# A change to a kernel

A Trainium2 kernel in raw Bass. Each change is traced through the code before it is run; then its result is given, and at the end why.

## The inputs

From the reference program:

~~~python
D_MODEL = 2048
BATCH = 1
SEQ = 256
DEPTH = 1
HEAD_DIM = 64
MIX_WIDTH = D_MODEL
SWA_WIDTH = 3 * MIX_WIDTH // 8
SWA_HEADS = SWA_WIDTH // HEAD_DIM
SWA_KV_HEADS = SWA_HEADS // 3
SWA_GROUP = SWA_HEADS // SWA_KV_HEADS
WINDOW = 128
SWA_BLOCK = 128
REL_BUCKETS = 32
REL_MAX_DIST = 128
GLA_WIDTH = 3 * MIX_WIDTH // 8
GLA_HEADS = 4
GLA_DV = GLA_WIDTH // GLA_HEADS
GLA_DK = GLA_DV // 2
GLA_LOWRANK = 16
GLA_CHUNK = 64
GATE_NORMALIZER = 16.0
GATE_LOG_MIN = -1.0
SB_WIDTH = MIX_WIDTH - SWA_WIDTH - GLA_WIDTH
SB_HEADS = SB_WIDTH // HEAD_DIM
SB_BLOCK = 128
D_FF = 4 * D_MODEL
RMS_EPS = 1e-6
NEG_INF = -1e30
PROJ_SIZES = (
    SWA_WIDTH, SWA_KV_HEADS * HEAD_DIM, SWA_KV_HEADS * HEAD_DIM,
    GLA_HEADS * GLA_DK, GLA_HEADS * GLA_DK, GLA_WIDTH, GLA_WIDTH, GLA_LOWRANK,
    SB_WIDTH, SB_WIDTH, SB_WIDTH,
)
PROJ_WIDTH = sum(PROJ_SIZES)
HEAD_DIM_2 = 128
N_Q_HEADS = 8
N_KV_HEADS = 2
GQA_GROUP = N_Q_HEADS // N_KV_HEADS
ATTN_WIDTH = N_Q_HEADS * HEAD_DIM_2
def setup_inputs(seed=0):
    out = dict(first_inputs(seed))
    for name, value in second_inputs(seed + 1).items():
        if name != "x":
            out[name + "_2"] = value
    return out
def setup_inputs(seed=0):
    import zlib
    import numpy as np
    out = dict(_drawn_inputs(seed))
    spreads = {}
    factors = {'swa_sinks': 4.109,
     'gla_gate_b': 4.218,
     'gla_norm': 3.739,
     'sb_out_norm': 2.838,
     'rel_bias_table_2': 8.0,
     'b_ada_2': 2.762,
     'pre_norm_g_2': 8.0,
     'post_norm_g_2': 8.0,
     'attn_sink_2': 8.0,
     'pool_scale_2': 8.0,
     'b_merge_2': 39.248,
     'swa_out_norm': 2.961}
    for name, (base, spread) in spreads.items():
        noise = np.random.default_rng([zlib.crc32(name.encode()), seed]).standard_normal(out[name].shape)
        drawn = base * np.exp(spread * noise) if base else spread * noise
        out[name] = __import__('jax').numpy.asarray(drawn.astype(out[name].dtype))
    for name, factor in factors.items():
        out[name] = (out[name] * factor).astype(out[name].dtype)
    return out
~~~

## The kernel

This version passes the check below. Parts that the changes do not touch are left out, as marked.

~~~python
import math
from contextlib import ExitStack
import numpy as np
import concourse.bass as bass
from concourse import mybir
from concourse.alu_op_type import AluOpType as ALU
P = 128
D_MODEL = 2048
TOK = 256
NT = TOK // P
KC = D_MODEL // P
NW = 512
D_FF = 4 * D_MODEL
EPS = 1e-6
NEG = -1e30
HD = 64
SWA_HEADS, SWA_KV, SWA_GROUP, SWA_W = 12, 4, 3, 768
GLA_HEADS, GLA_DK, GLA_DV, GLA_RANK, GLA_CHUNK = 4, 96, 192, 16, 64
SB_HEADS, SB_W = 8, 512
Q_HEADS2, KV_HEADS2, HD2 = 8, 2, 128
POOL_SIZES = (2, 4, 8, 16)
PGW = 256
PAD = max(POOL_SIZES) // 2
BUCKETS = 32
WINDOW = 128
TAB = 512
BUCKET_ROWS = BUCKETS + 1
RAW, SPLIT, AHEAD = 8, 4, 3
SUB = 2
WARM_UP = (2, 3, 4)
ADA_W = 3 * D_MODEL // 4
GRP = 32
FOLD = slice(32, 32 + GRP)
ADA_ROWS = 3 * D_MODEL // P
V_MIX, V_MLP, V_PRE, V_GAIN, V_C, V_POOL, V_FIN, V_MER, V_COLS = 0, 16, 32, 48, 64, 80, 88, 104, 136
C_ID, C_TRI, C_REV, C_SUFFIX, C_STRICT, C_NEG, C_ONES, C_CHUNK = range(8)
def constants():
    a, b = np.arange(P)[:, None], np.arange(P)[None, :]
    same = (a // GLA_CHUNK) == (b // GLA_CHUNK)
    chunk = np.zeros((P, P))
    chunk[:, 0], chunk[:, 1] = np.arange(P) < GLA_CHUNK, np.arange(P) >= GLA_CHUNK
    chunk[:, FOLD] = np.arange(P)[:, None] % GRP == np.arange(GRP)[None, :]
    mats = [a == b, (a <= b) & same, (a > b) & same, a >= b, a < b,
            np.where(a < b, 0.0, NEG), np.ones((P, P)), chunk]
    mats = np.stack([np.asarray(m, np.float32) for m in mats], 1)
    def buckets(n, exact, span):
        f = np.float32
        ratio = np.log(np.maximum(n, 1).astype(f) / f(exact)).astype(f) / f(math.log(WINDOW / exact))
        large = exact + (ratio * f(span - exact)).astype(np.int32)
        return np.where(n < exact, n, np.minimum(large, span - 1))
    dist = np.arange(TAB) - (TOK - 1)
    one = np.zeros((2, BUCKET_ROWS, TAB), np.float32)
    causal = np.where((dist >= 0) & (dist < WINDOW), buckets(np.maximum(dist, 0), BUCKETS // 2, BUCKETS), BUCKETS)
    half = BUCKETS // 2
    both = np.where(-dist > 0, half, 0) + buckets(np.abs(dist), half // 2, half)
    both = np.where(np.abs(dist) <= WINDOW, both, BUCKETS)
    one[0, causal, np.arange(TAB)] = 1.0
    one[1, both, np.arange(TAB)] = 1.0
    one = np.ascontiguousarray(one.transpose(1, 0, 2))
    edge = np.ones((len(POOL_SIZES), 2, PAD), np.float32)
    for g, w in enumerate(POOL_SIZES):
        for k in range(PAD):
            edge[g, 0, k] = np.float32(w) / np.float32(min(k + w // 2, w))
            edge[g, 1, k] = np.float32(w) / np.float32(min(w // 2 + PAD - k, w))
    return mats, one, edge
SWA_END = SWA_W + 2 * SWA_KV * HD
BLR_AT = SWA_END + 2 * GLA_HEADS * GLA_DK + 2 * GLA_HEADS * GLA_DV
SB_AT = BLR_AT + GLA_RANK
TAIL_AT = SWA_END + 4 * NW
ALL = tuple(range(KC // SUB))
IN_COLS = [(0, NW), (NW, NW), (2 * NW, SWA_END - 2 * NW),
# ... lines 72 to 75 left out
O_BANK = [2, 3, 0, 1]
IN2_TURNED = [2, 4, 4, 4, 4, 4, 4, 4, 4]
SPLIT_AT = 60
H2_UNITS = [(0, 1), (1, 2), (2, 4), (4, 6), (6, 8)]
def straight_subs():
    def block(w, col, n, pairs, lhs, bank, first=True, last=True, turned=0):
        return [(w, P * SUB * p, col, n, lhs, SUB * p, bank, first and k == 0, last and k == len(pairs) - 1, turned)
                for k, p in enumerate(pairs)]
# ... lines 84 to 100 left out
STRAIGHT = straight_subs()
QUARTERS = 4
ADA_OPS = [0, 2, 4, 6, 7, 9, 11, 13, 14, 16, 18, 20, 21, 23, 25, 27, 28, 30, 32, 34, 35, 37, 39, 41, 42, 44, 46, 48,
           49, 51, 53, 55]
ADA_LOADS = [5 + 7 * _v // 2 for _v in range(16)]
MLP_SUBS, MERGE_SUBS = 8 * len(ALL), 3 * len(ALL)
PHASE = {}
# ... lines 108 to 113 left out
SUBS = _at
OUT_AT = 8 * len(IN_COLS)
HALVED = 28
SWA_PAIRS = [(0, 3), (1, 4), (2, 5), (6, 9), (7, 10), (8, 11), (12, 13), (14, 15)]
SWA_ORDER = [(0, 3, 1, 4, 2, 5), (6, 9, 7, 10, 8, 11), (0, 3, 1, 4, 2, 5, 6, 9, 7, 10, 8, 11)]
SB_ORDER = (0, 2, 1, 3)
STAGES = []
def stage(phase, slot, name, P=0, A=0, D=0, G=0):
    STAGES.append((phase, slot, name, dict(P=P, A=A, D=D, G=G)))
# ... lines 123 to 137 left out
        stage("P1", 39, "sb_T0", P=1, A=1, D=1)
    stage("P1", _s + 4, f"swa_S{_g}", P=1, A=1, D=3)
    if _g == 2:
        stage("P1", 40, "in4", A=1)
    stage("P1", _s + 5, f"swa_V{_g}", P=1, D=1)
stage("P1", 42, "sb_T1", P=1, A=1, D=1)
stage("P1", 43, "sb_Z0", P=1, A=2)
stage("P1", 44, "sb_P0", A=2)
stage("P1", 46, "sb_Q0", D=2)
stage("P1", 49, "sb_S0", P=1, D=2)
stage("P1", 50, "in5", A=1)
stage("P1", 52, "sb_W0", A=1)
stage("P1", 55, "sb_V0", P=1, D=1)
stage("P1", 56, "sb_Z1", P=1, A=2)
stage("P1", 57, "sb_P1", A=2)
stage("P1", 57, "gla_ones", G=1)
stage("P1", 59, "sb_Q1", D=2)
stage("P1", 60, "in6", A=1)
stage("P1", 62, "sb_S1", P=1, D=2)
stage("P1", 64, "sb_W1", A=1)
stage("P1", 64, "in7", A=1)
stage("P1", 65, "sb_V1", P=1, D=1)
stage("P1", 66, "gla_A", P=1, A=1)
stage("P1", 66, "sb_N", A=2, G=2)
stage("P1", 68, "gla_B", P=1, A=3)
stage("P1", 69, "sb_M", D=1)
stage("P1", 70, "gla_K", D=2)
stage("P1", 71, "in8", A=1)
stage("P1", 71, "gla_H", A=1, D=1)
stage("P1", 73, "gla_C", P=1, A=1)
stage("P1", 75, "gla_D", D=1)
stage("P1", 75, "swa_N", A=2, G=2)
stage("P1", 77, "gla_E", P=1, A=1, D=1)
stage("P1", 78, "swa_M", D=1)
stage("P1", 79, "gla_F", P=1, D=1)
stage("P1", 79, "in9", A=1)
stage("P1", 81, "gla_G01", P=1, D=2)
stage("P1", 83, "gla_G2", P=1, D=1)
stage("P1", 86, "mix_T0", P=4, A=4, D=4)
stage("P1", 87, "in10", A=1)
stage("P1", 88, "mix_T1", P=1, A=1, D=1)
stage("P1", 89, "gla_O", P=1, A=1, G=2)
stage("P1", 90, "gla_R", A=1)
stage("P1", 92, "gla_N", D=1)
stage("P1", 94, "mix_T2", P=3, A=3, D=3)
for _n, _s in enumerate((100, 103, 111, 119)):
    stage("P1", _s, f"out{_n}", D=2)
    if _n == 3:
# ... lines 186 to 253 left out
    for phase, (_, _, turns) in PHASE.items():
# ... lines 255 to 266 left out
BASE, TURN, BY_SLOT = counts()
assert [s[:2] for s in STAGES] == sorted([s[:2] for s in STAGES]), "stages in the order of their slots"
def step(e, name, k, turn=None):
    phase, before_, steps = BASE[name]
    assert 0 <= k <= steps[e], (e, name, k)
    n = before_[e] + k
    return n if turn is None else turn * TURN[phase][e] + n
def done(e, name, turn=None):
    return step(e, name, BASE[name][2][e], turn)
def program(nc, t, out):
    f32, f32r = mybir.dt.float32, mybir.dt.float32r
    ACT = mybir.ActivationFunctionType
    AX = mybir.AxisListType
    ctx = ExitStack()
    with ctx:
        def sem(name):
            return ctx.enter_context(nc.semaphore(name))
        KB = 1024
        base = (nc.sbuf_base + 31) // 32 * 32
        room = nc.sbuf_usable_end - base
        ctx.enter_context(nc.sbuf_tensor("fence", [P, room // 4 - 16], f32))
        def put(name, at, shape, dt=f32):
            size = (4 * int(np.prod(shape[1:])) + 31) // 32 * 32
            assert at + size <= room - 64, (name, at, size, room)
            return nc.alloc_sbuf_tensor_at(name, shape, dt, offset=base + at), at + size
        raw, at = put("raw", 0, [P, RAW, SUB, NW])
        w_hi, at = put("w_hi", at, [P, SPLIT, SUB, NW], f32r)
        w_lo, at = put("w_lo", at, [P, SPLIT, SUB, NW], f32r)
        x, at = put("x_res", at, [P, NT, D_MODEL])
        X_AT = at
        x_pair, at = put("X_pair", at, [P, KC, 2, TOK], f32r)
        x_hi, x_lo = x_pair[:, :, 0, :], x_pair[:, :, 1, :]
        mats, at = put("mats", at, [P, 8, P])
        vecs, at = put("vecs_sb", at, [P, V_COLS])
        stat, at = put("stat", at, [P, 96])
        small, at = put("small", at, [P, 96])
        half, at = put("minus_half", at, [P, 8])
        cs, at = put("c_silu", at, [P, KC])
        ada_v, at = put("ada_v", at, [P, 2, KC])
        pre_g, at = put("pre_gain", at, [P, KC])
        sinks, at = put("sinks", at, [P, SWA_HEADS + Q_HEADS2])
        nsinks, at = put("nsinks", at, [P, SWA_HEADS + Q_HEADS2])
        AR = at
        Y_AT = (room - 64 - 32 * KB) // 32 * 32
        y_pair, _ = put("Y_pair", Y_AT, [P, KC, 2, TOK], f32r)
        y_hi, y_lo = y_pair[:, :, 0, :], y_pair[:, :, 1, :]
        swa, at = put("swa", AR, [P, NT, SWA_END])
        sbp, at = put("sbp", at, [P, NT, 3 * SB_W])
        gla, at = put("gla", at, [P, NT, SB_AT - SWA_END])
        M1_AT = at
        bias1, at = put("bias1", M1_AT, [P, SWA_HEADS, TOK])
        HT_AT = at
        heads_T, _ = put("heads_T", HT_AT, [P, 8, TOK])
        at = HT_AT + 16 * KB
        PR_AT = at
        probs, at = put("probs", PR_AT, [P, 1536])
        probs_T, at = put("probs_T", at, [P, 1536])
        soft, at = put("soft", at, [P, 1536])
        sum_m, at = put("sum_mats", at, [P, 2, P], f32r)
        assert at <= room - 64, (at, room)
        onehot, _ = put("onehot_sb", PR_AT, [BUCKET_ROWS, 2, TAB])
        rel, _ = put("rel_sb", PR_AT + 4 * KB, [BUCKET_ROWS, SWA_HEADS + Q_HEADS2])
        tab, _ = put("tab_sb", PR_AT + 8 * KB, [SWA_HEADS, 2, TAB])
        GW = GLA_HEADS * GLA_DK
        GV = GLA_HEADS * GLA_DV
        lg, at = put("log_gate", M1_AT, [P, NT, GW])
        lg_hi, _ = put("log_gate_hi", at, [P, NT, GW], f32r)
        e_dec, at = put("e_dec", at, [P, NT, GW])
        lg_lo, _ = put("log_gate_lo", at, [P, NT, GW], f32r)
        e_inv, at = put("e_inv", at, [P, NT, GW])
        e_end, at = put("e_end", at, [P, NT, GW])
        assert at <= HT_AT
        qd_T, at = put("qd_T", HT_AT, [GLA_DK, NT, GLA_HEADS, P])
        ki_T, at = put("ki_T", at, [GLA_DK, NT, GLA_HEADS, P])
        sc_T, at = put("sc_T", at, [P, NT, GLA_HEADS, P])
        blr_T, at = put("blr_T", at, [GLA_RANK + 1, TOK])
        gw, at = put("gw_sb", at, [GLA_RANK + 1, GW])
        dec, at = put("decay", at, [GLA_DK, GLA_HEADS, 2 * NT])
        assert at <= PR_AT
        state, at = put("state", PR_AT, [GLA_DK, 3, GLA_HEADS, GLA_DV])
        k_inv, at = put("k_inv", PR_AT + 9 * KB, [P, NT, GW])
        ada_w, at = put("ada_w", AR, [P, 2, ADA_W])
        hid, at = put("hid", at, [P, NT, NW])
        x_nf, at = put("x_nf", at, [P, NT, NW])
        norm_f, at = put("norm_f", at, [P, D_MODEL])
        acc, at = put("ada_acc", at, [P, ADA_W])
        acc_T, at = put("ada_acc_T", at, [P, ADA_W])
        at = max(at, AR + 48 * KB)
        ada_sum, at = put("ada_sum", at, [P, QUARTERS * ADA_W // GRP])
        gate_T, _ = put("gate_T", at, [KC, P])
        b_ada, at = put("b_ada", at, [ADA_ROWS, P])
        post, at = put("post_gain", at, [KC, P])
        gate_v, at = put("gate_v", at, [P, KC])
        row, at = put("gate_row", at, [P, D_MODEL])
        assert at <= Y_AT, (at, Y_AT)
        y_n, _ = put("y_n", X_AT, [P, NT, D_MODEL])
        tmp_T, _ = put("tmp_T", X_AT + 16 * KB, [P, 4, NW])
# ... lines 364 to 367 left out
        w_grp, _ = put("w_grp", X_AT + 16 * KB, [P, 4, 2, PGW])
        assert at2 <= X_AT + 32 * KB
        ya, at = put("ya", AR, [P, Q_HEADS2, TOK])
        v2, at = put("v2", at, [P, NT, KV_HEADS2 * P])
        probs2_T, at = put("probs2_T", AR + 12 * KB, [P, 4, 2, P])
        ga, at = put("ga", at, [P, 8, TOK])
        yp, _ = put("yp", at, [P, 8, TOK])
        u, at = put("u", at, [P, 8, PAD + TOK + PAD])
        gp, at = put("gp", at, [P, 8, TOK])
        sums, at = put("window_sums", at, [P, 2, 2, PAD + TOK + PAD])
        assert at <= AR + 48 * KB
        pool_edge, _ = put("pool_edge", AR + 10 * KB, [P, 4, 2, PAD])
        sig, at = put("sig", AR, [P, 2, 4, TOK])
        br, _ = put("br", at, [P, 4, TOK])
        m_hi, at = put("M_hi", AR + 16 * KB, [P, KC, TOK], f32r)
        m_lo, at = put("M_lo", at, [P, KC, TOK], f32r)
        o_sb, _ = put("o_sb", AR, [P, NT, D_MODEL])
        sq, at = put("sq", X_AT, [P, NT, NW])
        diag, _ = put("diag", at, [P, P])
        G = ctx.enter_context(nc.psum_tensor("G", [P, 2, NT, NW], f32))
        S = ctx.enter_context(nc.psum_tensor("S", [P, 4, NW], f32))
        gate_row = nc.dram_tensor("gate_scratch", (KC, P), f32, kind="Internal").ap()
        scratch = nc.dram_tensor("bias_scratch", (SWA_HEADS + Q_HEADS2, TAB), f32, kind="Internal").ap()
        ident = mats[:, C_ID, :]
        OPER = {"X": (x_hi, x_lo), "Y": (y_hi, y_lo), "M": (m_hi, m_lo)}
        PAIR = {"X": x_pair, "Y": y_pair}
        def token_bank(bank, tt):
            return G[:, bank, tt, :] if bank < 2 else S[:, 2 * (bank - 2) + tt, :]
        def turn_bank(name, k):
            if name.startswith("x_T"):
                return S[:, int(name[-1]) % 3, :]
            return G[:, 1, k, :] if name == "res_T3" else S[:, k % 4, :]
        def unit_bank(k):
            lo, hi = H2_UNITS[k]
            return (G[:, 0, 1, :] if k == 4 else S[:, k, :])[:, 0:TOK * (hi - lo)]
        def chunk_tmp(c):
            return tmp_T[:, c // 2, TOK * (c % 2):TOK * (c % 2 + 1)]
        def scaled(k, tt=1):
            return step("D", "h2_S0", k + 1) if k < 3 and tt == 0 else step("D", "h2_T0", (1, 2, 3, 8, 11)[k])
        def halves_made(chunk):
            k = next(k for k, (lo, hi) in enumerate(H2_UNITS) if lo <= chunk < hi)
            return step("D", "h2_T0", (5, 7, 10, 13, 15)[k])
        S_BANKS = [S[:, k, :] for k in range(4)]
        G_BANKS = [G[:, k // 2, k % 2, :] for k in range(4)]
# ... lines 412 to 415 left out
        pe_side, act_side, dve_side, pool_side = (sem(n) for n in ("pe_side", "act_side", "dve_side", "pool_side"))
        SIDE = dict(P=pe_side, A=act_side, D=dve_side, G=pool_side)
# ... lines 418 to 428 left out
        zeros_ready = sem("zeros_ready")
        def enter(eng, name, turn=None):
            phase, before_, _ = BASE[name]
            for e in "PADG":
                if before_[e]:
                    n = before_[e]
                    eng.wait_ge(SIDE[e], n if turn is None else turn * TURN[phase][e] + n)
        def walk(eng, main, stages, ahead, first, unrolled=(), peeled=()):
            for phase, (at0, n, turns) in PHASE.items():
# ... lines 438 to 479 left out
        def count(s, loop, k=0):
            return s + k if loop is None else loop[0] * loop[1] + s + k
        def swa_head(h):
            p, up = next((p, h == pair[1]) for p, pair in enumerate(SWA_PAIRS) if h in pair)
            return heads_T[HD * up:HD * (up + 1), p, :]
        def moved_heads(b, to, from_):
            low, high = (to[:, 6 * HD * k:6 * HD * (k + 1)].rearrange("p (n u d) -> p u n d", u=2, d=HD) for k in range(2))
            heads = from_.rearrange("p (h d) -> p h d", d=HD)
            if b == 0:
                return [(low, heads[:, 0:6, :].rearrange("p (u n) d -> p u n d", u=2)), (high[:, 0, 0:2, :], heads[:, 6:8, :])]
            return [(high[:, 0, 2, :], heads[:, 0, :]), (high[:, 1, :, :], heads[:, 1:4, :]),
                    (to[:, SWA_W:SWA_W + SWA_KV * HD], from_[:, NW - SWA_KV * HD:])]
        def x_chunks(name):
            k = int(name[-1])
            return [2 * k, 2 * k + 1]
        def mix_chunks(name):
            return {"0": [0, 1, 2, 3, 4, 5, 12, 13], "1": [14, 15], "2": list(range(6, 12))}[name[-1]]
        def last_chunks(name):
            k = int(name[-1])
            return list(range(8)) if k == 0 else [2 * k + 6, 2 * k + 7]
        def chunked(tile):
            return tile[:, :, :].rearrange("p a (c q) -> p (a c) q", q=TOK)
        right = x_nf[:, :, :].rearrange("p a (c q) -> p (a c) q", q=TOK)
        def halves_of(four, k):
            banks = S[:, :, :] if four is S else G[:, :, :, :].rearrange("p a b q -> p (a b) q")
            return banks[:, :, TOK * k:TOK * (k + 1)]
        block = ctx.enter_context(nc.Block())
        def width(s):
            a0, n0, _ = PHASE["P1"]
            return STRAIGHT["P1"][s][3] if s < a0 + n0 else NW
        @block.sync
        def _(sp):
            def load(s, loop, w, row0, col, n):
                if s >= RAW:
                    sp.wait_ge(lo_ready, count(s, loop, 1 - RAW))
                k = s % RAW
                sp.dma_start(raw[:, k, :, 0:n], w[row0:row0 + P * SUB, col].rearrange("(c p) n -> p c n", p=P)
                             ).then_inc(raw_in[k], 16)
            def load_dyn(s, loop, w, row0, col):
                sp.wait_ge(lo_ready, count(s, loop, 1 - RAW))
                k = s % RAW
                sp.dma_start(raw[:, k, :, :], w[row0, col].rearrange("(c p) n -> p c n", p=P)
                             ).then_inc(raw_in[k], 16)
            def load_x(k):
                sp.dma_start(x[:, :, TOK * k:TOK * (k + 1)], t["x"][:, TOK * k:TOK * (k + 1)]
                             .rearrange("(t p) n -> p t n", p=P)).then_inc(x_in[k], 16)
            def straight(phase):
                at0 = PHASE[phase][0]
                for s, (w, row0, col, n, *_r) in enumerate(STRAIGHT[phase]):
                    if phase == "P1" and s == 0:
                        sp.dma_start(raw[:, 0, 0, 0:n], t[w][row0:row0 + P, col:col + n]).then_inc(first_in, 16)
                        sp.dma_start(raw[:, 0, 1, 0:n], t[w][row0 + P:row0 + 2 * P, col:col + n]).then_inc(raw_in[0], 16)
                        continue
                    if phase == "P1" and s < 8:
                        load_x(s)
                    load(at0 + s, None, t[w], row0, slice(col, col + n), n)
# ... lines 536 to 572 left out
        def _(pe):
            def swap(out_, in_):
                return nc.tensor.transpose(out_, in_, ident)
# ... lines 576 to 615 left out
            def gemm_pair(s, loop, slot, lhs, c0, banks, first, last):
                pe.wait_ge(lo_ready, count(s, loop, 1))
                both = PAIR[lhs]
                for c in range(SUB):
                    for j, bank in enumerate(banks):
                        cut = slice(P * j, P * (j + 1))
                        nc.tensor.matmul(bank, w_hi[:, s % SPLIT, c, cut],
                                         both[:, c0 + c, :, :].rearrange("p a q -> p (a q)"),
                                         start=first and c == 0, stop=False, skip_group_check=True)
                        ins = nc.tensor.matmul(bank[:, 0:TOK], w_lo[:, s % SPLIT, c, cut], both[:, c0 + c, 0, :],
                                               start=False, stop=last and c == SUB - 1, skip_group_check=True)
                ins.then_inc(used, 1)
            def turn_units(units):
                for k in units:
                    lo, hi = H2_UNITS[k]
                    for tt in range(NT):
                        pe.wait_ge(dve_side, scaled(k, tt))
                        for c in range(lo, hi):
                            at_ = TOK * (c - lo) + P * tt
                            ins = swap(unit_bank(k)[:, at_:at_ + P], y_n[:, tt, P * c:P * (c + 1)])
                    ins.then_inc(pe_side, 1)
            def warm_up(n):
                for _ in range(n):
                    nc.tensor.matmul(S[:, 3, :], soft[:, 0:P], soft[:, 0:NW], start=True, stop=True)
            waits = {}
            def need(phase, s, e, value):
                waits.setdefault((phase, s), []).append((SIDE[e], value))
# ... lines 643 to 725 left out
            def turn_chunks(name, src, chunks, i=None, gain=None):
# ... lines 727 to 732 left out
                for k in range(len(chunks) // 2):
                    if name.startswith("res_T"):
                        pe.wait_ge(dve_side, step("D", name.replace("res_T", "out"), k + 1))
                    if k >= 4:
                        pe.wait_ge(act_side, step("A", name, k - 3, i))
# ... lines 738 to 743 left out
            def fold(out_, c0, n):
                nc.tensor.matmul(out_, b_ada[:, :], mats[0:ADA_ROWS, C_ID, c0:c0 + n], start=True, stop=False,
                                 skip_group_check=True)
                sums = ada_sum[:, 4 * c0:4 * (c0 + n)].rearrange("p (c q) -> p q c", q=P // GRP)
                for q in range(P // GRP):
                    ins = nc.tensor.matmul(out_[GRP * q:GRP * (q + 1), :], mats[:, C_CHUNK, FOLD], sums[:, q, :],
                                           start=False, stop=True, skip_group_check=True)
                ins.then_inc(pe_side, 1)
            def cols(tile, at=0):
                return lambda c: (lambda tt: tile[:, tt, P * (c - at):P * (c - at + 1)])
            def stages(name, i):
# ... lines 755 to 847 left out
                                nc.tensor.matmul(S[:, k // 2, TOK * (k % 2):TOK * (k % 2 + 1)], keys[:, 0:P], q,
                                                 start=True, stop=True)
                            else:
                                ins = nc.tensor.matmul(S[:, 2 + k // 2, P * (k % 2):P * (k % 2 + 1)], keys[:, P:TOK],
                                                       q[:, P:TOK], start=True, stop=True)
                    ins.then_inc(pe_side, 1)
                elif name[:4] == "sb_S":
                    pe.wait_ge(const_in, 48)
                    for a in range(2):
                        nc.tensor.matmul(S[:, a, :], mats[:, C_SUFFIX, :], soft[:, NW * a:NW * (a + 1)],
                                         start=True, stop=False)
                        late = S[:, a, :].rearrange("p (h q) -> p h q", h=2)[:, :, P:TOK]
                        nc.tensor.matmul(late, mats[:, C_ONES, :], soft[:, 2 * NW + TOK * a:2 * NW + TOK * (a + 1)]
                                         .rearrange("p (h q) -> p h q", h=2), start=False, stop=True)
                    nc.tensor.matmul(S[:, 2, :], mats[:, C_SUFFIX, :], soft[:, 2 * NW:3 * NW],
                                     start=True, stop=True).then_inc(pe_side, 1)
                elif name[:4] == "sb_V":
                    for k in range(4):
                        h = SB_ORDER[k]
                        v = 2 * SB_W + HD * (4 * int(name[-1]) + h)
                        w0 = probs_T[:, TOK * k:TOK * (k + 1)]
                        nc.tensor.matmul(S[:, 3, HD * h:HD * (h + 1)], w0[:, 0:P], sbp[:, 0, v:v + HD],
                                         start=True, stop=True)
                        o_ = S[:, 3, TOK + HD * h:TOK + HD * (h + 1)]
                        nc.tensor.matmul(o_, w0[:, P:TOK], sbp[:, 0, v:v + HD], start=True, stop=False)
# ... lines 873 to 973 left out
            pe.wait_ge(act_side, step("A", "fin_1", 1))
            nc.tensor.matmul(S[:, 2, :], diag[:, :], o_sb[:, 1, 0:NW], start=False, stop=True).then_inc(pe_side, 1)
        @block.scalar
        def _(act):
            def main(s, loop, slot, *_r):
# ... lines 979 to 981 left out
                if s == 0 and loop is None:
                    act.wait_ge(first_in, 16)
                    nc.scalar.activation(w_hi[:, 0, 0, 0:n], raw[:, 0, 0, 0:n], ACT.Copy).then_inc(first_hi, 1)
                    act.wait_ge(raw_in[0], 16)
                    nc.scalar.activation(w_hi[:, 0, 1, 0:n], raw[:, 0, 1, 0:n], ACT.Copy).then_inc(hi_ready, 1)
                    return
                act.wait_ge(raw_in[k], v if loop is None else loop[0] * (16 * loop[1] // RAW) + v)
                if s >= SPLIT:
                    act.wait_ge(used, count(s, loop, 1 - SPLIT))
                nc.scalar.activation(w_hi[:, s % SPLIT, :, 0:n], raw[:, k, :, 0:n], ACT.Copy).then_inc(hi_ready, 1)
            def halves(name, dst, chunks, i=None, gain=None):
                enter(act, name, i)
                if name == "x_T0":
                    act.wait_ge(vecs_in, 16)
                for k in range(len(chunks) // 2):
# ... lines 997 to 1001 left out
                    if gain is None:
                        nc.scalar.activation(dst[:, c:c + 2, :], src, ACT.Copy).then_inc(act_side, 1)
                    else:
                        for d in range(2):
# ... lines 1006 to 1008 left out
            def mean_square(name, tile, n, col):
                flat = S[:, :, :].rearrange("p a b -> p (a b)") if name == "x_stat" else soft[:, :]
                for tt in range(NT):
                    if tt:
                        act.wait_ge(act_side, step("A", name, tt))
                    nc.scalar.activation(flat[:, 0:n], tile(tt), ACT.Square, scale=n ** -0.5,
                                         accum_out=stat[:, col + tt:col + tt + 1]).then_inc(act_side, 1)
            def stages(name, i):
# ... lines 1017 to 1051 left out
                elif name == "bias_tab":
                    act.wait_ge(pe_side, done("P", name))
                    nc.scalar.activation(tab[:, 0, :], S[0:SWA_HEADS, 0, :], ACT.Copy)
                    nc.scalar.activation(tab[0:Q_HEADS2, 1, :], S[0:Q_HEADS2, 1, :], ACT.Copy).then_inc(act_side, 1)
                elif name[:3] == "inb":
                    b = int(name[3:])
# ... lines 1058 to 1083 left out
                elif name == "swa_T":
                    act.wait_ge(pe_side, done("P", name))
                    nc.scalar.activation(heads_T[:, 0:4, :], S[:, 0:2, :].rearrange("p a (h q) -> p (a h) q", h=2),
                                         ACT.Copy).then_inc(act_side, 1)
                elif name in ("sb_T0", "sb_T1"):
                    act.wait_ge(pe_side, done("P", name))
                    p = 4 * int(name[-1])
                    nc.scalar.activation(heads_T[:, p:p + 2, :], S[:, 0, :].rearrange("p (h q) -> p h q", h=2),
                                         ACT.Copy).then_inc(act_side, 1)
                elif name[:5] == "swa_E":
                    g = int(name[-1])
# ... lines 1095 to 1102 left out
                elif name[:5] == "swa_S":
                    act.wait_ge(pe_side, done("P", name))
                    nc.scalar.activation(probs_T[:, 0:1024], S[:, 0:2, :].rearrange("p a b -> p (a b)"),
                                         ACT.Copy).then_inc(act_side, 1)
                elif name == "swa_N":
                    mean_square(name, lambda tt: swa[:, tt, 0:SWA_W], SWA_W, 4)
# ... lines 1109 to 1114 left out
                        nc.scalar.activation(dst[:, 2 * NW:3 * NW].rearrange("p (a b) -> p a b", a=2), S[:, 2:4, 0:TOK], f,
                                             scale=HD ** -0.5).then_inc(act_side, 1)
                elif name[:4] == "sb_P":
                    nc.scalar.activation(probs_T[:, :], probs_T[:, :], ACT.Exp, scale=-1.0).then_inc(act_side, 1)
                    act.wait_ge(act_side, step("A", name, 1))
                    nc.scalar.activation(soft[:, :], probs_T[:, :], ACT.Ln, bias=1.0).then_inc(act_side, 1)
                elif name == "gla_H":
                    act.wait_ge(dve_side, done("D", "gla_K"))
                    nc.scalar.activation(lg_hi[:, :, :], lg[:, :, :], ACT.Copy).then_inc(act_side, 1)
                elif name[:4] == "sb_W":
                    nc.scalar.activation(probs_T[:, :], probs[:, :], ACT.Exp).then_inc(act_side, 1)
                elif name == "gla_A":
                    act.wait_ge(pe_side, done("P", name))
                    nc.scalar.activation(blr_T[0:GLA_RANK, :], S[0:GLA_RANK, 0, 0:TOK], ACT.Copy).then_inc(act_side, 1)
                elif name == "gla_B":
                    act.wait_ge(pe_side, done("P", name))
                    nc.scalar.activation(e_dec[:, :, :], S[:, 1:3, 0:GW], ACT.Abs).then_inc(act_side, 1)
                    act.wait_ge(act_side, step("A", name, 1))
                    nc.scalar.activation(e_inv[:, :, :], e_dec[:, :, :], ACT.Exp, scale=-1.0).then_inc(act_side, 1)
# ... lines 1134 to 1142 left out
                elif name == "gla_E":
                    act.wait_ge(pe_side, done("P", name))
                    nc.scalar.activation(qd_T[:, :, :, :], S[0:GLA_DK, 0:2, :].rearrange("p t (h q) -> p t h q", h=4),
                                         ACT.Copy).then_inc(act_side, 1)
                elif name == "gla_O":
                    act.wait_ge(pe_side, done("P", name))
# ... lines 1149 to 1162 left out
                elif name[:2] == "up":
                    b = int(name[2:])
                    act.wait_ge(used, count(PHASE["P2"][0], (i, MLP_SUBS), 8 * (b + 1)))
                    nc.scalar.activation(right[:, :, :], halves_of((S, G)[b % 2], 1), ACT.Copy).then_inc(act_side, 1)
                elif name[:3] == "hid":
                    b = int(name[3:])
                    act.wait_ge(dve_side, done("D", f"up{b}", i))
                    nc.scalar.activation(x_hi[:, 4 * b:4 * b + 4, :], chunked(hid), ACT.Copy).then_inc(act_side, 1)
                elif name in ("down3_0", "down3_sq"):
                    tt, from_ = (0, "down3_0") if name == "down3_0" else (1, "down3_1")
# ... lines 1173 to 1201 left out
                elif name[:5] == "win_S":
                    act.wait_ge(pe_side, done("P", name))
                    nc.scalar.activation(probs2_T[:, 0:2, :, :], S[:, 0, :].rearrange("p (h k q) -> p h k q", h=2, k=2),
                                         ACT.Copy).then_inc(act_side, 1)
                elif name == "pool_W":
                    act.wait_ge(pe_side, done("P", name))
                    nc.scalar.activation(yp[:, 0:4, :], S[:, 0:2, :].rearrange("p a (c q) -> p (a c) q", q=TOK),
                                         ACT.Copy).then_inc(act_side, 1)
                elif name[:2] in ("ya", "yp"):
                    n, c = int(name[-1]), 8 * (name[1] == "p")
                    act.wait_ge(dve_side, step("D", name, 1))
                    nc.scalar.activation(x_hi[:, c + 4 * n:c + 4 * n + 4, :], (yp if c else ya)[:, 4 * n:4 * n + 4, :],
                                         ACT.Copy).then_inc(act_side, 1)
                elif name in ("gate_a", "gate_p"):
                    k = 0 if name == "gate_a" else 1
# ... lines 1217 to 1229 left out
                elif name == "fin_1":
                    act.wait_ge(pool_side, done("G", "o3_1"))
                    nc.scalar.activation(diag[:, :], ident, ACT.Copy, scale=stat[:, 59:60]).then_inc(act_side, 1)
                elif name[0] == "o":
                    n = int(name[1:])
# ... lines 1235 to 1243 left out
            act.wait_ge(pe_side, done("P", "fin_1"))
            nc.scalar.activation(o_sb[:, 1, 0:NW], S[:, 2, :], ACT.Copy).then_inc(act_side, 1)
            act.wait_ge(act_side, done("A", "fin_1"))
            act.dma_start(out[P:2 * P, 0:NW], o_sb[:, 1, 0:NW]).then_inc(out_done, 16)
        @block.vector
        def _(dve):
# ... lines 1250 to 1288 left out
            def add_halves(dst, four):
                banks = four[:, :, :].rearrange("p b (h q) -> p b q h", h=2) if four is S else \
                    four[:, :, :, :].rearrange("p a b (h q) -> p (a b) q h", h=2)
                return nc.vector.tensor_reduce(dst, banks, axis=AX.X, op=ALU.add)
            def wide(ap, n):
                return ap.unsqueeze(2).broadcast_to([ap.shape[0], ap.shape[1], n])
            def softmax_max(name, parts, dst, nh, sink0, scale):
                for src, to, bias in parts:
                    ins = nc.vector.scalar_tensor_tensor(to, src, scale, bias, ALU.mult, ALU.add)
                ins.then_inc(dve_side, 1)
                dve.wait_ge(dve_side, step("D", name, 1))
                nc.vector.tensor_reduce(small[:, 0:nh], dst, axis=AX.X, op=ALU.max).then_inc(dve_side, 1)
                dve.wait_ge(dve_side, step("D", name, 2))
                nc.vector.scalar_tensor_tensor(small[:, 12:12 + nh], small[:, 0:nh], -1.0, nsinks[:, sink0:sink0 + nh],
                                               ALU.mult, ALU.min).then_inc(dve_side, 1)
                dve.wait_ge(dve_side, step("D", name, 3))
                nc.vector.tensor_tensor(small[:, 24:24 + nh], sinks[:, sink0:sink0 + nh], small[:, 12:12 + nh],
                                        ALU.add).then_inc(dve_side, 1)
            def convert_behind(c):
                s = PHASE["P3"][0] + AHEAD - 1
                dve.wait_ge(hi_ready, s + 1)
                ins = nc.vector.tensor_tensor(w_lo[:, s % SPLIT, c, :], raw[:, s % RAW, c, :], w_hi[:, s % SPLIT, c, :],
                                              ALU.subtract)
                if c == SUB - 1:
                    ins.then_inc(lo_ready, 1)
            def softmax_sum(name, nh):
                first_step = 1 if name[:5] == "win_M" else 2
                nc.vector.tensor_tensor(small[:, 60:60 + nh], small[:, 36:36 + nh], small[:, 48:48 + nh],
                                        ALU.add).then_inc(dve_side, 1)
                dve.wait_ge(dve_side, step("D", name, first_step))
                nc.vector.reciprocal(small[:, 72:72 + nh], small[:, 60:60 + nh]).then_inc(dve_side, 1)
            def stages(name, i):
# ... lines 1321 to 1341 left out
                if name == "h2_T0":
                    dve.wait_ge(dve_side, done("D", "fs1"))
                    for turned_too, k, halves_ in ((False, 0, (1,)), (False, 1, (1,)), (False, 2, (1,)), (True, 0, ()), (True, 1, ()),
# ... lines 1345 to 1360 left out
                        dve.wait_ge(dve_side, halves_made(lo) - 1)
                        nc.vector.tensor_tensor(y_lo[:, lo:hi, :], whole, y_hi[:, lo:hi, :], ALU.subtract).then_inc(dve_side, 1)
                    return
                if name == "h2_scale":
# ... lines 1365 to 1371 left out
                if name.startswith("h2_T"):
                    enter(dve, name)
                    for k in range(len(last_chunks(name)) // 2):
# ... lines 1375 to 1379 left out
                        nc.vector.tensor_tensor(y_lo[:, c:c + 2, :], whole, y_hi[:, c:c + 2, :],
                                                ALU.subtract).then_inc(dve_side, 1)
                if name[:3] == "h2_":
                    return
# ... lines 1384 to 1430 left out
                elif name[:4] == "sb_Q":
                    nc.vector.scalar_tensor_tensor(soft[:, :], probs[:, :], 0.0, soft[:, :], ALU.max, ALU.add).then_inc(dve_side, 1)
                    dve.wait_ge(dve_side, step("D", name, 1))
                    strict = mats[:, C_STRICT, :].unsqueeze(1).broadcast_to([P, 4, P])
# ... lines 1435 to 1438 left out
                elif name[:4] == "sb_S":
                    dve.wait_ge(pe_side, done("P", name))
                    nc.vector.tensor_tensor(probs[:, :], probs[:, :], S[:, 0:3, :].rearrange("p a b -> p (a b)"),
                                            ALU.subtract).then_inc(dve_side, 1)
                    dve.wait_ge(dve_side, step("D", name, 1))
                    neg = mats[:, C_NEG, :].unsqueeze(1).broadcast_to([P, 4, P])
                    a = probs[:, 0:1024].rearrange("p (h q) -> p h q", h=4)[:, :, 0:P]
                    b = probs[:, 1024:1536].rearrange("p (h q) -> p h q", h=4)
                    nc.vector.tensor_tensor(a, a, neg, ALU.add)
                    nc.vector.tensor_tensor(b, b, neg, ALU.add).then_inc(dve_side, 1)
                elif name == "gla_H":
                    dve.wait_ge(act_side, done("A", name))
                    nc.vector.tensor_tensor(lg_lo[:, :, :], lg[:, :, :], lg_hi[:, :, :], ALU.subtract).then_inc(dve_side, 1)
                elif name[:4] == "sb_V":
                    dve.wait_ge(pe_side, done("P", name))
                    c = 4 * HD * int(name[-1])
                    nc.vector.tensor_copy(sbp[:, :, c:c + 4 * HD], S[:, 3, :].rearrange("p (t n) -> p t n", t=2)).then_inc(dve_side, 1)
                elif name == "gla_K":
                    nc.vector.scalar_tensor_tensor(lg[:, :, :], S[:, 1:3, 0:GW], 0.0, e_end[:, :, :], ALU.min, ALU.subtract
                                                   ).then_inc(dve_side, 1)
                    dve.wait_ge(dve_side, step("D", name, 1))
                    nc.vector.tensor_scalar(lg[:, :, :], lg[:, :, :], 1.0 / 16.0, -1.0, ALU.mult, ALU.max).then_inc(dve_side, 1)
                elif name == "gla_D":
# ... lines 1462 to 1469 left out
                elif name == "gla_F":
                    dve.wait_ge(pe_side, done("P", name))
                    nc.vector.tensor_tensor(sc_T[:, :, :, :].rearrange("p t h q -> p (t h) q"),
                                            S[:, 0:2, :].rearrange("p t (h q) -> p (t h) q", h=4),
                                            mats[:, C_TRI, :].unsqueeze(1).broadcast_to([P, 8, P]), ALU.mult).then_inc(dve_side, 1)
                elif name[:5] == "gla_G":
                    n = int(name[-1])
# ... lines 1477 to 1511 left out
                elif name[:3] == "hid":
                    b = int(name[3:])
                    dve.wait_ge(act_side, done("A", name, i))
                    nc.vector.tensor_tensor(x_lo[:, 4 * b:4 * b + 4, :], chunked(hid), x_hi[:, 4 * b:4 * b + 4, :],
                                            ALU.subtract).then_inc(dve_side, 1)
                elif name == "mlp_rms":
                    nc.vector.tensor_reduce(stat[:, 40:42], stat[:, 32:40].rearrange("p (t n) -> p t n", t=2), axis=AX.X,
# ... lines 1519 to 1556 left out
                    dve.wait_ge(dve_side, step("D", name, 1, i))
                    nc.vector.scalar_tensor_tensor(stat[:, 88 + tt:89 + tt], stat[:, 84 + tt:85 + tt], EPS, stat[:, 86 + tt:87 + tt],
                                                   ALU.mult, ALU.add).then_inc(dve_side, 1)
                elif name[:5] == "x_fin":
                    tt = int(name[-1])
                    nc.vector.scalar_tensor_tensor(x[:, tt, :], x[:, tt, :], stat[:, 84 + tt:85 + tt], norm_f[:, :],
                                                   ALU.mult, ALU.mult).then_inc(dve_side, 1)
                elif name == "vectors":
                    dve.wait_ge(const_in, 48)
                    nc.vector.tensor_copy(sum_m[:, :, :], mats[:, C_TRI:C_REV + 1, :])
                    nc.vector.tensor_scalar(nsinks[:, :], sinks[:, :], -1.0, None, ALU.mult)
                    nc.vector.tensor_tensor(pre_g[:, :], vecs[:, V_PRE:V_PRE + KC], vecs[:, V_FIN:V_FIN + KC],
                                            ALU.mult).then_inc(dve_side, 1)
                elif name == "gate_sum":
                    dve.wait_ge(pe_side, done("P", name))
                    nc.vector.tensor_copy(gate_v[:, :], S[:, 0, 0:KC]).then_inc(dve_side, 1)
                elif name == "gate_row":
                    dve.wait_ge(pe_side, done("P", name))
                    dve.wait_ge(post_in, 16)
# ... lines 1576 to 1599 left out
                elif name in ("pool_0", "pool_1", "pool_2", "pool_3"):
# ... lines 1601 to 1617 left out
                    nc.vector.scalar_tensor_tensor(mid, total, 1.0 / POOL_SIZES[g], mid,
                                                   ALU.mult, ALU.subtract).then_inc(dve_side, 1)
                elif name == "pool_W":
                    dve.wait_ge(pe_side, done("P", name))
                    nc.vector.tensor_copy(yp[:, 4:8, :], S[:, 2:4, :].rearrange("p a (c q) -> p (a c) q", q=TOK)).then_inc(dve_side, 1)
                elif name[:2] in ("ya", "yp"):
# ... lines 1624 to 1633 left out
                    nc.vector.tensor_tensor(x_lo[:, c + n:c + n + 4, :], y[:, n:n + 4, :], x_hi[:, c + n:c + n + 4, :],
                                            ALU.subtract).then_inc(dve_side, 1)
                elif name in ("gate_a", "gate_p"):
                    k = 0 if name == "gate_a" else 1
# ... lines 1638 to 1672 left out
                else:
                    raise AssertionError(name)
            nc.vector.memset(soft[:, 0:NW], 0.0).then_inc(zeros_ready, 1)
            walk(dve, main, stages, AHEAD, AHEAD, peeled=("P2",))
        @block.gpsimd
        def _(pool):
            def one_over_rms(name, src, dst, n, k0=0):
                nc.gpsimd.tensor_scalar(stat[:, dst:dst + n], stat[:, src:src + n], EPS, None, ALU.add).then_inc(pool_side, 1)
                pool.wait_ge(pool_side, step("G", name, k0 + 1))
                nc.gpsimd.tensor_tensor(stat[:, dst:dst + n], stat[:, dst:dst + n], half[:, 0:n], ALU.pow).then_inc(pool_side, 1)
            def load(dst, src, arrived):
                pool.dma_start(dst, src).then_inc(arrived, 16)
            def skewed(at_, heads):
                ap = scratch[:, :]
                return bass.AP(tensor=ap.tensor, offset=at_, ap=[[1, P], [TAB, heads], [1, TOK]])
# ... lines 1688 to 1702 left out
            pool.wait_ge(tab_out, 32)
            load(bias1[:, :, :], skewed(P, SWA_HEADS), bias1_in)
            enter(pool, "x_stat")
            pool.wait_ge(act_side, done("A", "x_stat"))
            one_over_rms("x_stat", 0, 2, 2)
            enter(pool, "gla_ones")
            nc.gpsimd.memset(blr_T[:, :], 1.0).then_inc(pool_side, 1)
            load(gw[0:GLA_RANK, :], t["gla_gate_w"], gate_w_in)
            load(gw[GLA_RANK:GLA_RANK + 1, :], t["gla_gate_b"], gate_w_in)
            enter(pool, "sb_N")
            pool.wait_ge(act_side, done("A", "sb_N"))
            one_over_rms("sb_N", 8, 10, 2)
            enter(pool, "swa_N")
            pool.wait_ge(act_side, done("A", "swa_N"))
            one_over_rms("swa_N", 4, 6, 2)
            enter(pool, "gla_O")
            pool.wait_ge(act_side, done("A", "gla_O"))
            one_over_rms("gla_O", 16, 24, 8)
            enter(pool, "out1")
            pool.sem_inc(ada_free, 3)
            load(b_ada[:, :], t["b_ada_2"].rearrange("a (c p) -> (a c) p", p=P), b_ada_in)
            load(post[:, :], t["post_norm_g_2"].rearrange("(c p) -> c p", p=P), post_in)
            load(norm_f[:, :], t["norm_final"].partition_broadcast(P), norm_f_in)
            with pool.Fori(0, QUARTERS) as i:
# ... lines 1727 to 1744 left out
            with pool.Fori(0, QUARTERS) as i:
# ... lines 1746 to 1751 left out
                nc.gpsimd.tensor_tensor(m_lo[:, bass.ds(i * 4, 4), :], sig[:, 0, :, :], m_hi[:, bass.ds(i * 4, 4), :],
                                        ALU.subtract).then_inc(pool_side, 1)
            for tt in range(NT):
                pool.wait_ge(dve_side, step("D", f"o3_{tt}", 1))
                nc.gpsimd.tensor_tensor(stat[:, 58 + tt:59 + tt], stat[:, 58 + tt:59 + tt], half[:, 0:1], ALU.pow).then_inc(pool_side, 1)
WEIGHTS = ("w_in", "w_out", "w_mlp_in", "w_mlp_out", "w_ada_2", "w_in_2", "w_merge_2", "w_branch_attn_2",
           "w_branch_pool_2", "w_out_2", "w_pool_group_2", "gla_gate_w")
def kernel(**inputs):
# ... lines 1760 to 1762 left out
    def by_feature(v):
        return v.reshape(-1, P).T
    gains = np.concatenate([a["swa_out_norm"][0]] + [a["gla_norm"][0]] * GLA_HEADS + [a["sb_out_norm"][0]])
    mats, onehot, pool_m = constants()
# ... lines 1767 to 1776 left out
    t = {k: nc.dram_tensor(f"in_{k}", v.shape, mybir.dt.from_np(v.dtype), kind="ExternalInput").ap()
         for k, v in arrays.items()}
    out = nc.dram_tensor("out", (TOK, D_MODEL), mybir.dt.float32, kind="ExternalOutput").ap()
# ... lines 1780 to 1783 left out
~~~

## The check

Each version is built for the chip and then run in the instruction-level simulator with its race detector on. The run must end, and the outputs must be finite and agree with the reference within bounds. A version can fail by a data race, a semaphore race, a deadlock, NaN or inf, wrong values, a read of memory that it has not written, or a refusal by the build. The simulator fills memory that was never written with NaN and refuses most reads of bytes that still belong to an earlier tile.

## Change 1, to the kernel above

~~~diff
--- before.py
+++ after.py
@@ -34,6 +34,7 @@
 ADA_ROWS = 3 * D_MODEL // P
 V_MIX, V_MLP, V_PRE, V_GAIN, V_C, V_POOL, V_FIN, V_MER, V_COLS = 0, 16, 32, 48, 64, 80, 88, 104, 136
 C_ID, C_TRI, C_REV, C_SUFFIX, C_STRICT, C_NEG, C_ONES, C_CHUNK = range(8)
+M_TRI, M_REV, M_SUFFIX, M_ONES = range(4)
 def constants():
     a, b = np.arange(P)[:, None], np.arange(P)[None, :]
     same = (a // GLA_CHUNK) == (b // GLA_CHUNK)
@@ -144,23 +145,23 @@
 stage("P1", 43, "sb_Z0", P=1, A=2)
 stage("P1", 44, "sb_P0", A=2)
 stage("P1", 46, "sb_Q0", D=2)
-stage("P1", 49, "sb_S0", P=1, D=2)
+stage("P1", 49, "sb_H0", A=1, D=1)
 stage("P1", 50, "in5", A=1)
-stage("P1", 52, "sb_W0", A=1)
+stage("P1", 51, "sb_S0", P=1, D=2)
+stage("P1", 54, "sb_W0", A=1)
 stage("P1", 55, "sb_V0", P=1, D=1)
 stage("P1", 56, "sb_Z1", P=1, A=2)
 stage("P1", 57, "sb_P1", A=2)
 stage("P1", 57, "gla_ones", G=1)
 stage("P1", 59, "sb_Q1", D=2)
 stage("P1", 60, "in6", A=1)
-stage("P1", 62, "sb_S1", P=1, D=2)
-stage("P1", 64, "sb_W1", A=1)
+stage("P1", 62, "sb_H1", A=1, D=1)
+stage("P1", 64, "sb_S1", P=1, D=2)
 stage("P1", 64, "in7", A=1)
-stage("P1", 65, "sb_V1", P=1, D=1)
+stage("P1", 66, "sb_W1", A=1)
 stage("P1", 66, "gla_A", P=1, A=1)
-stage("P1", 66, "sb_N", A=2, G=2)
+stage("P1", 67, "sb_V1", P=1, D=1)
 stage("P1", 68, "gla_B", P=1, A=3)
-stage("P1", 69, "sb_M", D=1)
 stage("P1", 70, "gla_K", D=2)
 stage("P1", 71, "in8", A=1)
 stage("P1", 71, "gla_H", A=1, D=1)
@@ -172,7 +173,9 @@
 stage("P1", 79, "gla_F", P=1, D=1)
 stage("P1", 79, "in9", A=1)
 stage("P1", 81, "gla_G01", P=1, D=2)
+stage("P1", 81, "sb_N", A=2, G=2)
 stage("P1", 83, "gla_G2", P=1, D=1)
+stage("P1", 84, "sb_M", D=1)
 stage("P1", 86, "mix_T0", P=4, A=4, D=4)
 stage("P1", 87, "in10", A=1)
 stage("P1", 88, "mix_T1", P=1, A=1, D=1)
@@ -320,9 +323,11 @@
         at = HT_AT + 16 * KB
         PR_AT = at
         probs, at = put("probs", PR_AT, [P, 1536])
+        soft_hi, _ = put("soft_hi", at, [P, 1536], f32r)
         probs_T, at = put("probs_T", at, [P, 1536])
+        soft_lo, _ = put("soft_lo", at, [P, 1536], f32r)
         soft, at = put("soft", at, [P, 1536])
-        sum_m, at = put("sum_mats", at, [P, 2, P], f32r)
+        sum_m, at = put("sum_mats", at, [P, 4, P], f32r)
         assert at <= room - 64, (at, room)
         onehot, _ = put("onehot_sb", PR_AT, [BUCKET_ROWS, 2, TAB])
         rel, _ = put("rel_sb", PR_AT + 4 * KB, [BUCKET_ROWS, SWA_HEADS + Q_HEADS2])
@@ -854,13 +859,18 @@
                 elif name[:4] == "sb_S":
                     pe.wait_ge(const_in, 48)
                     for a in range(2):
-                        nc.tensor.matmul(S[:, a, :], mats[:, C_SUFFIX, :], soft[:, NW * a:NW * (a + 1)],
-                                         start=True, stop=False)
                         late = S[:, a, :].rearrange("p (h q) -> p h q", h=2)[:, :, P:TOK]
-                        nc.tensor.matmul(late, mats[:, C_ONES, :], soft[:, 2 * NW + TOK * a:2 * NW + TOK * (a + 1)]
-                                         .rearrange("p (h q) -> p h q", h=2), start=False, stop=True)
-                    nc.tensor.matmul(S[:, 2, :], mats[:, C_SUFFIX, :], soft[:, 2 * NW:3 * NW],
-                                     start=True, stop=True).then_inc(pe_side, 1)
+                        for half_ in (soft_hi, soft_lo):
+                            nc.tensor.matmul(S[:, a, :], sum_m[:, M_SUFFIX, :], half_[:, NW * a:NW * (a + 1)],
+                                             start=half_ is soft_hi, stop=False, skip_group_check=True)
+                        for half_ in (soft_hi, soft_lo):
+                            nc.tensor.matmul(late, sum_m[:, M_ONES, :], half_[:, 2 * NW + TOK * a:2 * NW + TOK * (a + 1)]
+                                             .rearrange("p (h q) -> p h q", h=2), start=False, stop=half_ is soft_lo,
+                                             skip_group_check=True)
+                    for half_ in (soft_hi, soft_lo):
+                        ins = nc.tensor.matmul(S[:, 2, :], sum_m[:, M_SUFFIX, :], half_[:, 2 * NW:3 * NW],
+                                               start=half_ is soft_hi, stop=half_ is soft_lo, skip_group_check=True)
+                    ins.then_inc(pe_side, 1)
                 elif name[:4] == "sb_V":
                     for k in range(4):
                         h = SB_ORDER[k]
@@ -1121,6 +1131,9 @@
                 elif name == "gla_H":
                     act.wait_ge(dve_side, done("D", "gla_K"))
                     nc.scalar.activation(lg_hi[:, :, :], lg[:, :, :], ACT.Copy).then_inc(act_side, 1)
+                elif name[:4] == "sb_H":
+                    act.wait_ge(dve_side, done("D", name.replace("H", "Q")))
+                    nc.scalar.activation(soft_hi[:, :], soft[:, :], ACT.Copy).then_inc(act_side, 1)
                 elif name[:4] == "sb_W":
                     nc.scalar.activation(probs_T[:, :], probs[:, :], ACT.Exp).then_inc(act_side, 1)
                 elif name == "gla_A":
@@ -1449,6 +1462,9 @@
                 elif name == "gla_H":
                     dve.wait_ge(act_side, done("A", name))
                     nc.vector.tensor_tensor(lg_lo[:, :, :], lg[:, :, :], lg_hi[:, :, :], ALU.subtract).then_inc(dve_side, 1)
+                elif name[:4] == "sb_H":
+                    dve.wait_ge(act_side, done("A", name))
+                    nc.vector.tensor_tensor(soft_lo[:, :], soft[:, :], soft_hi[:, :], ALU.subtract).then_inc(dve_side, 1)
                 elif name[:4] == "sb_V":
                     dve.wait_ge(pe_side, done("P", name))
                     c = 4 * HD * int(name[-1])
@@ -1563,7 +1579,8 @@
                                                    ALU.mult, ALU.mult).then_inc(dve_side, 1)
                 elif name == "vectors":
                     dve.wait_ge(const_in, 48)
-                    nc.vector.tensor_copy(sum_m[:, :, :], mats[:, C_TRI:C_REV + 1, :])
+                    nc.vector.tensor_copy(sum_m[:, M_TRI:M_SUFFIX + 1, :], mats[:, C_TRI:C_SUFFIX + 1, :])
+                    nc.vector.tensor_copy(sum_m[:, M_ONES, :], mats[:, C_ONES, :])
                     nc.vector.tensor_scalar(nsinks[:, :], sinks[:, :], -1.0, None, ALU.mult)
                     nc.vector.tensor_tensor(pre_g[:, :], vecs[:, V_PRE:V_PRE + KC], vecs[:, V_FIN:V_FIN + KC],
                                             ALU.mult).then_inc(dve_side, 1)
@@ -1709,12 +1726,12 @@
             nc.gpsimd.memset(blr_T[:, :], 1.0).then_inc(pool_side, 1)
             load(gw[0:GLA_RANK, :], t["gla_gate_w"], gate_w_in)
             load(gw[GLA_RANK:GLA_RANK + 1, :], t["gla_gate_b"], gate_w_in)
+            enter(pool, "swa_N")
+            pool.wait_ge(act_side, done("A", "swa_N"))
+            one_over_rms("swa_N", 4, 6, 2)
             enter(pool, "sb_N")
             pool.wait_ge(act_side, done("A", "sb_N"))
             one_over_rms("sb_N", 8, 10, 2)
-            enter(pool, "swa_N")
-            pool.wait_ge(act_side, done("A", "swa_N"))
-            one_over_rms("swa_N", 4, 6, 2)
             enter(pool, "gla_O")
             pool.wait_ge(act_side, done("A", "gla_O"))
             one_over_rms("gla_O", 16, 24, 8)
~~~

### Trace

1. The hunks in order.
- New indices M_TRI, M_REV, M_SUFFIX, M_ONES = 0..3 into `sum_m`.
- Stages: `sb_H0` (slot 49, A=1, D=1) and `sb_H1` (62) are new; `sb_S0` 51, `sb_W0` 54, `sb_S1` 64, `sb_W1` 66, `sb_V1` 67.
- `sb_N` moves from 66 to 81, `sb_M` from 69 to 84.
- `soft_hi` (f32r) aliases `probs_T`, `soft_lo` (f32r) aliases `soft`; `sum_m` grows from 2 to 4 matrices.
- PE `sb_S`: ten f32r matmuls into S banks 0, 1, 2, one `pe_side` increment.
- ACT `sb_H`: `soft` copied to `soft_hi`.
- DVE `sb_H`: `soft_lo = soft - soft_hi`.
- DVE `vectors`: fills four matrices of `sum_m`.
- Pool: `swa_N` block before `sb_N`.

2. How stages are ordered. `enter` waits on each `SIDE[e]` for `before_[e]`. `counts` and `walk` are left out, so the exact definition of `before_` is not printed. The printed code constrains it: ACT `sb_W` reads `probs` with no wait of its own, and DVE `gla_K` reads S with none, so both rest on entry covering earlier stages. `step` numbers increments as `before_[e] + k`, so `before_` counts the increments of all stages earlier in the list. The sort assertion is on (phase, slot): 49, 50, 51, 54, 55, 56, 57, 57, 59, 60, 62, 64, 64, 66, 66, 67, 68, 70 and 79, 79, 81, 81, 83, 84, 86 are nondecreasing.

3. Increment counts. ACT `sb_H` increments once, DVE `sb_H` once, matching A=1, D=1. PE `sb_S` ends with `ins.then_inc(pe_side, 1)`, P=1; the Trainium skill, "TensorE: Matmul & The Clock Gate", states matmuls complete in program order, so the last one covers all ten. Could a prefix branch capture `sb_H`? The printed prefixes, such as `sb_P`, `sb_W`, `sb_Q`, `sb_S`, `sb_V`, `hid`, `h2_`, do not match, and the branch stands beside `gla_H`. Some branches are left out.

4. `soft_hi` over `probs_T`. Earlier accesses: `sb_Z0` writes (partly hidden), `sb_P0` Exp in place, then Ln reads `probs_T` into `soft` with the increment. `sb_Q0` reads `soft` after entry over `sb_P0`, and ACT waits `done("D", "sb_Q0")`, so the Ln read is finished before the write. The same wait closes the read of `soft`. Lines 1435 to 1438 of `sb_Q` are left out, but they fall under that wait. For turn 1, PE `sb_V0` read `probs_T` at 55, ahead of `sb_Z1`, which already overwrote it after entry. No conflict here.

5. `soft_lo` over `soft`. The DVE waits `done("A", name)`, then writes the bytes it reads, element for element at equal addresses; an exact in-place operation. ACT's read of `soft` is complete. Both SBUF inputs start at partition 0. f32r outputs from ACT and DVE are 4-byte SBUF writes of the same form as `lg_hi`, `lg_lo`.

6. Ownership of bytes under names. After `sb_H0`, `probs_T` bytes belong to `soft_hi`. The next use of `probs_T` is `sb_W0`, which writes `probs_T[:, :]` whole before `sb_V0` reads it. After `sb_H0`, `soft` bytes belong to `soft_lo`. The next use of `soft` is `sb_P1`, Ln writing `soft[:, :]` whole. After `sb_H1`: `mean_square` for `swa_N` (75) and `sb_N` (81) writes `soft[:, 0:n]` as an output only. Does `gla_O` or `warm_up` read `soft`? `warm_up` reads `soft[:, 0:NW]`; `WARM_UP = (2, 3, 4)` and `zeros_ready` point to early slots, but its call is left out. `gla_O` is hidden. Printed reads all follow a write under their own name. `sb_W0` overwriting `soft_hi` follows DVE `sb_S0`, which waited on PE `done("P", name)`.

7. PE reads. PE `sb_S0` needs `soft_hi` and `soft_lo`; entry covers `sb_H0`, earlier in the list, for A and D. Before the change the same stage read `soft` from `sb_Q0` with only `const_in` printed, so entry is the only mechanism there; it applies equally to the new stage. `sum_m` comes from `vectors`, whose increment sits on its last instruction; its slot is left out. If it stands early in P1 (it also makes `nsinks`, which the SWA softmax needs before slot 40), entry at 51 covers it. The added copy writes a disjoint slice, index 3.

8. PSUM flags, a = 0. Hi SUFFIX with start writes the whole bank, 512 columns, clearing then setting all bits. Lo SUFFIX adds. `late` covers columns 128..255 and 384..511; hi and lo ONES read columns 1024..1279 and add. a = 1 uses bank 1, columns 512..1023 and 1280..1535. Bank 2 takes 1024..1535, start on hi, add on lo. Each bank has one start, on the first matmul of its accumulation chain, as the Trainium skill, "PSUM — Partial Sum Buffer", requires. M = 128, all four quadrants. Is a strided output with f32r legal? Runs are 128 contiguous elements; the Trainium skill does not say more, so a build refusal remains a small open risk.

9. Constants. `mats[:, C_TRI:C_SUFFIX + 1]` is indices 1..3: TRI, REV, SUFFIX into 0..2, and C_ONES = 6 into 3. The old slots 0, 1 keep TRI, REV. Values 0 and 1 are exact; hi + lo restores `soft` closely.

10. Space. `sum_m` grows 1 KiB per partition. Before AR: raw 32 KiB, w_hi 16, w_lo 16, x 16, X_pair 32, mats 4: 118,784 bytes; small tiles 544 + 384 + 384 + 32 + 64 + 128 + 64 + 96 + 96 = 1,792; AR = 120,576. SWA_END = 1280: swa 10,240; sbp 12,288; gla width 768 + 1536 + 16 = 2320, 18,560 bytes; bias1 12,288; heads 16,384; three buffers 18,432; `sum_m` 2,048. End: 210,816. `room` is not printed; the Trainium skill, "SBUF — State Buffer", gives about 208 KiB = 212,992, less 64 = 212,928. About 2,100 bytes remain if that figure holds. Y_pair overlays these bytes; the old `sum_m` already lay inside it, up to 209,792, and the new bytes are last read at slot 64.

11. Bank reuse after moves. `sb_S1` at 64 and `in7` at 64: `in7` reads a GEMM bank, its index hidden; it previously shared the slot with `sb_W1`, and list order still serializes entry. `gla_A` (66) writes S bank 0 after DVE `sb_S1` read it, earlier in the list. `sb_V1` (67) uses bank 3; `gla_B` banks 1, 2. `state` and `k_inv` overlay PR_AT from 75 or later, after `sb_V1` read `probs_T`. Does `sb_N` at 81 clobber them? `state` ends at 9,216, `k_inv` at 12,288, exactly where `soft` begins; no overlap.

12. Pool order. Stage order is now `swa_N` (75) then `sb_N` (81), and the pool code matches, so `step("G", ...)` values fit. `sb_M` (84) follows `sb_N` and precedes `mix_T0` (86), which uses chunks 12, 13. GEMM dependencies in `need` are hidden; a deadlock through `AHEAD` cannot be shown from printed lines.

13. Weighing. No fault follows from printed lines. The riskiest access is PE reading `soft_lo`, closed by `eng.wait_ge(SIDE[e], ...)` in `enter`; the in-place write is closed by `dve.wait_ge(act_side, done("A", name))`. Residual risks are the tight space, the strided f32r output and hidden bank schedules. The forecast is a pass.

Verdict before the run: it passes the check (chance of passing: 66 in 100).

### Result

The version passed the check.

## Why change 1 passed

A near version deadlocked:

~~~text
DeadlockException: Deadlock detected!
simulate(): machine quiescent with 5 timeline(s) still parked — deadlock:
  Core 0: ACT waits for PL, PL waits for PE, PE waits for ACT.
  The program has branches, so an instruction said to be still to come may never run.
  Core 0: ACT is stuck at I-10952 (EventSemaphore, just before kernel.py:1158): pool_side (Sem114) is 3 and must be >= 5. PL I-14984 (TensorScalarPtr, kernel.py:1697) would add 1, but comes 2 instructions after I-14982, where PL is stuck; 14 more instructions would add to it.
[cut]
~~~

From that version to this one:

~~~diff
--- before.py
+++ after.py
@@ -1727,10 +1727,10 @@
             load(gw[0:GLA_RANK, :], t["gla_gate_w"], gate_w_in)
             load(gw[GLA_RANK:GLA_RANK + 1, :], t["gla_gate_b"], gate_w_in)
+            enter(pool, "swa_N")
+            pool.wait_ge(act_side, done("A", "swa_N"))
+            one_over_rms("swa_N", 4, 6, 2)
             enter(pool, "sb_N")
             pool.wait_ge(act_side, done("A", "sb_N"))
             one_over_rms("sb_N", 8, 10, 2)
-            enter(pool, "swa_N")
-            pool.wait_ge(act_side, done("A", "swa_N"))
-            one_over_rms("swa_N", 4, 6, 2)
             enter(pool, "gla_O")
             pool.wait_ge(act_side, done("A", "gla_O"))
~~~

The change moves `sb_N` from slot 66 to 81, behind `swa_N` at 75. The pool code is written by hand, while `enter` and `step` take their values from `BASE`, which follows the stage list. So the pool blocks must stand in stage order; this rule comes from the code. The hunk places `enter(pool, "swa_N")` and `one_over_rms("swa_N", 4, 6, 2)` ahead of the `sb_N` block, which keeps that order.

The near version kept `sb_N` first. Its pool stream reached `enter(pool, "sb_N")` with neither block's increments made. The message shows `pool_side` at 3 with ACT needing 5. Three is the two increments of `x_stat` plus one of `gla_ones`; five adds the two of `swa_N`, so ACT is likely entering a stage after `swa_N`. The pool is stuck at I-14982, waiting for PE, likely the first wait in `enter(pool, "sb_N")`, which covers PE stages up to `gla_G01`. PE in turn waits for ACT, closing the cycle. I-14984, the next increment, lies behind that wait.

In the original kernel the same block order was safe because `sb_N` at 66 preceded `swa_N` at 75. The aliases `soft_hi` and `soft_lo` are closed by `done("D", name.replace("H", "Q"))` and `done("A", name)`. A chip run is not run.

The trace in hindsight. Step 12 decided it: the pool blocks match the new stage order, which the near version's deadlock shows to be necessary. The sums recount: AR 120,576, end 210,816, old end 209,792, `k_inv` ending 12,288 bytes past PR_AT, where `soft` begins. Steps 2 and 7 rested on the left-out `counts` and `walk` and on the slot of `vectors`; step 6 on the hidden `warm_up` call and `gla_O`; step 10 on an estimated `room`; step 11 on hidden banks. The pass settles that the space fits, that the build accepts the strided f32r output, and that the simulator finds no race or deadlock in the hidden schedules; it settles nothing about the chip.

To carry over. When stages are moved in a table from which semaphore counts are computed, check that every hand-written engine stream, such as the pool blocks here, lists its stages in the new order.
